# A change to a kernel

A Trainium2 kernel in raw Bass. Each change is traced through the code before it is run; then its result is given, and at the end why.

## The inputs

From the reference program:

~~~python
D_MODEL = 1024
BATCH = 1
SEQ = 1024
DEPTH = 2
N_META = 16
N_A_LAYERS = DEPTH // 2
N_B_LAYERS = DEPTH - N_A_LAYERS
POOL_WINDOWS = (2, 4, 8, 16)
N_POOL_GROUPS = len(POOL_WINDOWS)
POOL_GROUP_DIM = D_MODEL // N_POOL_GROUPS
HEAD_DIM = 64
N_Q_HEADS = D_MODEL // HEAD_DIM
N_KV_HEADS = max(1, N_Q_HEADS // 8)
GROUP = N_Q_HEADS // N_KV_HEADS
ATTN_DIM = N_Q_HEADS * HEAD_DIM
KV_DIM = N_KV_HEADS * HEAD_DIM
WINDOW = 128
BLOCK = 128
N_BUCKETS = 32
MAX_DISTANCE = 128
D_FF = (((8 * D_MODEL + 2) // 3 + 255) // 256) * 256
EPS = 1e-6
PAD_FRONT = (-N_META) % BLOCK
DEPTH_2 = 1
D_MIX = D_MODEL
D_A = D_MIX // 2
D_B = D_MIX - D_A
HEAD_A = 64
G_A = D_A // HEAD_A
HEAD_B = 64
H_B = D_B // HEAD_B
CHUNK = 128
DECAY_RANK = 64
ICLR_RANK = 64
LN_EPS = 1e-5
GN_EPS = 64e-5
ALPHA = (2 * DEPTH_2) ** 0.25
BETA = (8 * DEPTH_2) ** -0.25
N_COLS_A = 3 * D_A
N_COLS_B = 4 * D_B + DECAY_RANK + ICLR_RANK
N_COLS = N_COLS_A + N_COLS_B
_drawn_inputs = setup_inputs
def setup_inputs(seed=0):
    out = dict(first_inputs(seed))
    for name, value in second_inputs(seed + 1).items():
        if name != "x":
            out[name + "_2"] = value
    return out
def setup_inputs(seed=0):
    import zlib
    import numpy as np
    out = dict(_drawn_inputs(seed))
    spreads = {}
    factors = {'b_k': 24.984,
     'b_q': 3.522,
     'sinks': 8.0,
     'ln_v_g_2': 6.254,
     'ln_v_b_2': 28.554,
     'w_up_2': 4.854,
     'k_k_2': 25.876,
     'gn_g_2': 8.0,
     'gn_b_2': 42.921,
     'ln_b_2': 2.858,
     'b_spatial_2': 3.606}
    for name, (base, spread) in spreads.items():
        noise = np.random.default_rng([zlib.crc32(name.encode()), seed]).standard_normal(out[name].shape)
        drawn = base * np.exp(spread * noise) if base else spread * noise
        out[name] = __import__('jax').numpy.asarray(drawn.astype(out[name].dtype))
    for name, factor in factors.items():
        out[name] = (out[name] * factor).astype(out[name].dtype)
    return out
~~~

## The kernel

This version passes the check below. Parts that the changes do not touch are left out, as marked.

~~~python
import concourse.bass as bass
from concourse import mybir
from contextlib import ExitStack, contextmanager
from itertools import count, groupby
f32 = mybir.dt.float32
f32r = mybir.dt.float32r
ALU = mybir.AluOpType
ACT = mybir.ActivationFunctionType
P = 128
D = 1024
KC = D // P
SEQ = 1024
META = 16
NT = SEQ // P
TOK = META + SEQ
# ... lines 16 to 19 left out
HEADS = 16
KVH = 2
HD = 64
# ... lines 23 to 32 left out
C_MPREV = C_MBAND + 4 * META
C_HOT = C_MPREV + 4 * META
# ... lines 35 to 55 left out
def constants():
# ... lines 57 to 69 left out
    for u in range(C_DIST):
        d = 2 * P - 1 - u
        if 0 <= d < P:
# ... lines 73 to 76 left out
            c[b, C_HOT + u] = 1
        else:
            c[32, C_HOT + u] = 1
    same = (s // CHUNK) == (t // CHUNK)
# ... lines 81 to 95 left out
    for f in range(4):
        heads = 2 * f + i[:, None] // HD == np.arange(8)[None, :]
        c[:, C_IND + 8 * f:C_IND + 8 * (f + 1)] = heads
        c[0:8, C_BACK + P * f:C_BACK + P * (f + 1)] = heads.T
    return c
def rows_of(vector, n=P):
    return vector.rearrange("(a n) -> a n", a=1).broadcast_to([n, vector.shape[0]])
def lay_out(inputs):
# ... lines 104 to 121 left out
    a["cst"] = constants()
    return a
class Builder:
    def __init__(self, nc, ctx, ins, out):
        self.nc, self.ctx, self.ins, self.out = nc, ctx, ins, out
        self.eps = self.sb(ctx, "eps", [P, 1])
        self.ident = self.sb(ctx, "identity", [P, P])
        self.scopes = []
        self.Y = self.sb(ctx, "Y", [P, NT + 1, D])
        self.res = [nc.dram_tensor(f"residual{i}", [TOK, D], f32, kind="Internal").ap() for i in range(4)]
    def sb(self, ctx, name, shape, dt=f32, side="left"):
        return ctx.enter_context(self.nc.sbuf_tensor(name, shape, dt, side=side))
    def ps(self, ctx, name, shape, dt=f32):
        return ctx.enter_context(self.nc.psum_tensor(name, shape, dt))
    def sem(self, ctx, name):
        handle = ctx.enter_context(self.nc.semaphore(name))
        self.scopes[-1].append(handle)
        return handle
# ... lines 140 to 155 left out
    def alloc_x(self, ctx, name, tokens, side="left"):
        self.XH = self.sb(ctx, name + "XH", [P, KC, tokens], f32r, side)
        self.XL = self.sb(ctx, name + "XL", [P, KC, tokens], f32r, side)
def linker(eng, sem):
    n = [0]
    def link(ins):
        n[0] += 1
# ... lines 163 to 169 stand in the diff
    BANDS = C_MBAND - C_BAND
    XS = 6
    with b.stage() as ctx:
        cst = b.sb(ctx, "pool_constants", [P, C_HOT])
        xin = b.sb(ctx, "xin", [P, XS, D])
# ... lines 175 to 187 left out
        pt = b.ps(ctx, "pt", [P, KC, P])
        mx = b.ps(ctx, "mx", [P, 2, D])
        tp = b.ps(ctx, "pool_tp", [P, KC, P])
        loaded = [b.sem(ctx, f"pool_x{i}") for i in range(XS)]
# ... lines 192 to 197 stand in the diff
            return slice(TILES_META[t][0], TILES_META[t][0] + TILES_META[t][1])
        with nc.Block() as block:
            @block.sync
            def _(sp):
                def load(t):
# ... lines 203 to 205 left out
                    sp.dma_start(xin[0:rows(t), t % XS], residual(t)).then_inc(loaded[t % XS], 16)
                def keep(t):
                    sp.wait_ge(s["x"], t + 1)
                    sp.dma_start(store[cols(t), :], b.Y[0:rows(t), t]).then_inc(s["stored"], 16)
                load(0)
                load(1)
                sp.dma_start(cst[:, :], ins["cst"][:, 0:C_HOT]).then_inc(s["bands"], 16)
                sp.dma_start(gmix[:, :], ins["gains_mix"]).then_inc(s["weights"], 16)
                sp.dma_start(wraw[:, :, :], ins["pool_w"][0].rearrange("g (k p) d -> p (g k) d", p=P)).then_inc(s["weights"], 16)
                sp.dma_start(scale[:, :], rows_of(ins["pool_scale"][0])).then_inc(s["weights"], 16)
                load(2)
                sp.dma_start(gpost[:, :], rows_of(post_gain)).then_inc(s["gains"], 16)
                load(3)
                sp.dma_start(gpre[:, :], rows_of(pre_gain)).then_inc(s["gains"], 16)
# ... lines 220 to 233 stand in the diff
                    if t >= 3:
                        pool.wait_ge(s["pt"], t - 1)
                    src = cst[0:rows(t), C_BAND:C_MBAND] if t else cst[0:META, C_MBAND:C_HOT]
                    pool.tensor_scalar(bs[0:rows(t), t % 3, 0:src.shape[1]], src, st[0:rows(t), 2, t:t + 1], None, ALU.mult).then_inc(s["bs"], 1)
            @block.scalar
            def _(act):
                act.wait_ge(s["eps"], 1)
                def square(t, src, slot, row, total, root):
# ... lines 242 to 244 left out
                    act.activation(st[0:r, row + 1, t:t + 1], st[0:r, row, t:t + 1], ACT.Sqrt, bias=b.eps[0:r], scale=1.0 / D).then_inc(s[root], 1)
# ... lines 246 to 250 left out
                for k in range(N + 5):
# ... lines 252 to 269 left out
                    if 0 <= t < N:
                        act.wait_ge(s["tp"], t + 1)
                        act.activation(b.XH[:, :, cols(t)], tp[:, :, 0:rows(t)], ACT.Copy).then_inc(s["xh"], 1)
# ... lines 273 to 275 left out
            def _(dve):
# ... lines 277 to 281 left out
                for k in range(N + 5):
                    t = k - 5
                    if 0 <= t < N:
                        dve.wait_ge(s["xh"], t + 1)
                        dve.tensor_tensor(b.XL[:, :, cols(t)], tp[:, :, 0:rows(t)], b.XH[:, :, cols(t)].bitcast(f32), ALU.subtract).then_inc(s["xl"], 1)
# ... lines 287 to 298 left out
                    if 0 <= t < N:
# ... lines 300 to 303 left out
                        if t >= 2:
                            dve.wait_ge(s["tp"], t - 1)
# ... lines 306 to 309 left out
                    if k == 0:
                        dve.wait_ge(s["weights"], 48)
                        for c in range(2 * G):
                            dve.scalar_tensor_tensor(wraw[:, c], wraw[:, c], gmix[:, c:c + 1], scale[:, 256 * (c // 2):256 * (c // 2 + 1)], ALU.mult, ALU.mult).then_inc(s["wg"], 1)
                        for g in range(G):
                            dve.wait_ge(s["wh"], g + 1)
# ... lines 316 to 321 stand in the diff
                    for i in range(n):
                        pe.matmul(mx[:, 1, 0:512], xin[:, 1, 0:P], xin[:, 1, 0:512], start=True, stop=True)
                pe.wait_ge(loaded[1], 16)
                warm(2)
                pe.wait_ge(s["bands"], 16)
                for k in range(N + 4):
                    if k < N:
# ... lines 329 to 338 left out
                                rp = rows(k - 1)
                                c0 = G * rp + g * META
                                last = pe.matmul(pt[:, f, 0:META], xin[0:rp, (k - 1) % XS, f * P:(f + 1) * P], bs[0:rp, (k - 1) % 3, c0:c0 + META],
                                                 start=False, stop=True, skip_group_check=True)
# ... lines 343 to 353 stand in the diff
                        for f in range(KC):
                            last = pe.transpose(tp[:, f, 0:r], xn[0:r, t % 2, f * P:(f + 1) * P], b.ident[0:r, 0:r])
                        last.then_inc(s["tp"], 1)
                    t = k - 1
# ... lines 358 to 372 left out
class Tail:
    STEPS = 5
    def __init__(self, b, ctx, name, tiles, residual, store, post_gain, pre_gain=None, modulate=None, cols=None,
                 ready=None, junk=None, loads=2, slots=2, lag_2=2, lag_h=3, lag_l=None):
        self.b, self.tiles, self.residual, self.store = b, tiles, residual, store
        self.post_gain, self.pre_gain, self.modulate = post_gain, pre_gain, modulate
        self.loads, self.slots, self.N = loads, slots, len(tiles)
        self.lag_2, self.lag_h, self.lag_l = lag_2, lag_h, lag_l or slots + 2
        self.cols = cols or (lambda t: slice(tiles[t][0], tiles[t][0] + tiles[t][1]))
        self.ready = ready or (lambda eng, t: None)
        self.rx = b.sb(ctx, name + "rx", [P, loads, D])
        self.junk = junk if junk is not None else b.sb(ctx, name + "junk", [P, D])
        self.xn = b.sb(ctx, name + "xn", [P, 2, D])
        self.gpost = b.sb(ctx, name + "gpost", [P, D])
        self.gpre = b.sb(ctx, name + "gpre", [P, D]) if pre_gain is not None else None
        self.scale = b.sb(ctx, name + "scale", [P, D]) if modulate else None
        self.shift = b.sb(ctx, name + "shift", [P, D]) if modulate else None
        self.st = b.sb(ctx, name + "st", [P, 6, 9])
        self.tp = b.ps(ctx, name + "tp", [P, slots, KC, P])
        names = [f"rx{i}" for i in range(loads)] + ["gains", "ss1", "sd1", "r1", "xg", "x", "ss2", "sd2", "r2", "xn", "tp", "xh", "xl", "stored"]
        self.s = {n: b.sem(ctx, name + n) for n in names}
    def load_gains(self, sp):
        s = self.s["gains"]
        sp.dma_start(self.gpost[:, :], rows_of(self.post_gain)).then_inc(s, 16)
        self.gains = 16
        if self.gpre is not None:
            sp.dma_start(self.gpre[:, :], rows_of(self.pre_gain)).then_inc(s, 16)
            self.gains += 16
        if self.modulate:
            sp.dma_start(self.scale[:, :], rows_of(self.modulate[0])).then_inc(s, 16)
            sp.dma_start(self.shift[:, :], rows_of(self.modulate[1])).then_inc(s, 16)
            self.gains += 32
    def load(self, sp, t):
# ... lines 406 to 408 left out
        sp.dma_start(self.rx[0:r, t % self.loads], self.residual(t)).then_inc(self.s[f"rx{t % self.loads}"], 16)
    def keep(self, sp, t):
        c, r = self.tiles[t]
        sp.wait_ge(self.s["x"], t + 1)
        sp.dma_start(self.store[c:c + r, :], self.b.Y[0:r, t]).then_inc(self.s["stored"], 16)
    def sync(self, sp):
        ahead = self.loads - 1
        for t in range(ahead):
            self.load(sp, t)
        for t in range(self.N):
            if t + ahead < self.N:
                self.load(sp, t + ahead)
            self.keep(sp, t)
        sp.wait_ge(self.s["stored"], 16 * self.N)
    def gpsimd(self, pool):
        s, Y, xn = self.s, self.b.Y, self.xn
        for k in range(self.N + self.lag_2):
            if k < self.N:
                t, r = k, self.tiles[k][1]
                pool.wait_ge(s[f"rx{t % self.loads}"], 16 * (t // self.loads + 1))
                pool.wait_ge(s["xg"], t + 1)
                pool.tensor_tensor(Y[0:r, t], Y[0:r, t], self.rx[0:r, t % self.loads], ALU.add).then_inc(s["x"], 1)
            if k >= self.lag_2 and self.modulate:
                t = k - self.lag_2
                r = self.tiles[t][1]
                pool.wait_ge(s["r2"], t + 1)
                pool.tensor_tensor(xn[0:r, t % 2], xn[0:r, t % 2], self.shift[0:r], ALU.add).then_inc(s["xn"], 1)
    def _square(self, act, t, row, total, root):
# ... lines 437 to 439 left out
        act.activation(st[0:r, row + 1, t:t + 1], st[0:r, row, t:t + 1], ACT.Sqrt, bias=self.b.eps[0:r], scale=1.0 / D).then_inc(self.s[root], 1)
    def scalar(self, act, k):
# ... lines 442 to 445 left out
        if 0 <= k - lag < self.N and not self.modulate:
# ... lines 447 to 449 left out
            if self.gpre is None:
                r = self.tiles[t][1]
                act.wait_ge(s["r2"], t + 1)
                if t >= 2:
                    act.wait_ge(s["tp"], t - 1)
                act.activation(self.xn[0:r, t % 2], self.b.Y[0:r, t], ACT.Copy, scale=self.st[0:r, 5, t:t + 1]).then_inc(s["xn"], 1)
        if 0 <= k - self.lag_h < self.N:
            t = k - self.lag_h
            act.wait_ge(s["tp"], t + 1)
            act.activation(self.b.XH[:, :, self.cols(t)], self.tp[:, t % self.slots, :, 0:self.tiles[t][1]], ACT.Copy).then_inc(s["xh"], 1)
    def vector(self, dve, k):
# ... lines 461 to 472 left out
        if 0 <= k - self.lag_l < self.N:
# ... lines 474 to 476 left out
            dve.tensor_tensor(self.b.XL[:, :, o], self.tp[:, t % self.slots, :, 0:r], self.b.XH[:, :, o].bitcast(f32), ALU.subtract).then_inc(s["xl"], 1)
        if self.lag_2 > 1:
            self._second(dve, k - self.lag_2)
    def _second(self, dve, t):
# ... lines 481 to 484 left out
        if self.modulate:
            dve.wait_ge(s["x"], t + 1)
            if t >= 2:
                dve.wait_ge(s["tp"], t - 1)
            dve.tensor_tensor(xn[0:r, t % 2], Y[0:r, t], self.scale[0:r], ALU.mult).then_inc(s["r2"], 1)
        else:
            dve.wait_ge(s["sd2"], t + 1)
            dve.reciprocal(st[0:r, 5, t:t + 1], st[0:r, 4, t:t + 1]).then_inc(s["r2"], 1)
            if self.gpre is not None:
                dve.wait_ge(s["r2"], t + 1)
                if t >= 2:
                    dve.wait_ge(s["tp"], t - 1)
                dve.scalar_tensor_tensor(xn[0:r, t % 2], Y[0:r, t], st[0:r, 5, t:t + 1], self.gpre[0:r], ALU.mult, ALU.mult).then_inc(s["xn"], 1)
    def tensor(self, pe, t):
        r = self.tiles[t][1]
        pe.wait_ge(self.s["xn"], t + 1)
        if t >= self.slots:
            pe.wait_ge(self.s["xl"], t - self.slots + 1)
        for f in range(KC):
            last = pe.transpose(self.tp[:, t % self.slots, f, 0:r], self.xn[0:r, t % 2, f * P:(f + 1) * P], self.b.ident[0:r, 0:r])
        last.then_inc(self.s["tp"], 1)
def ffn_stage(b, name, layer, tiles, slices, tail_lag, make_tail):
    nc, ins = b.nc, b.ins
# ... lines 508 to 514 left out
    with b.stage() as ctx:
# ... lines 516 to 530 left out
        s_piece = [b.sem(ctx, f"{name}piece{i}") for i in range(PIECES)]
        s = {n: b.sem(ctx, name + n) for n in ("rg", "ru", "rd", "ghi", "uhi", "dhi", "glo", "ulo", "dlo", "unit", "silu", "mul", "hh", "hl", "down", "acc", "zero")}
# ... lines 533 to 754 left out
    def sync(self, sp, m):
        pass
    def gpsimd(self, pool):
        pass
# ... lines 759 to 762 left out
    def vector(self, dve, m):
        pass
    def tensor(self, pe, m):
        pass
PIECES = KC // 2
def project_features(b, name, chunks, small, evac_act, evac_dve=None, raws=3, guests=(), banks=4, within=False):
# ... lines 769 to 781 left out
    with b.stage(within) as ctx:
# ... lines 783 to 786 left out
        s = {n: b.sem(ctx, name + n) for n in ("r0", "r1", "r2", "small", "gains", "gained", "hi", "lo", "unit", "act", "dve")}
        for guest in guests:
            guest.units = s
        s_piece = [b.sem(ctx, f"{name}piece{i}") for i in range(PIECES)]
# ... lines 791 to 911 left out
def project_tokens(b, name, weights, parts, small, evac, on_act=False, slots=2, raws=3, make_tail=None, order=None, side=None):
    order = order or list(range(parts))
    LAG = 3
    with b.stage() as ctx:
# ... lines 916 to 919 left out
        s = {n: b.sem(ctx, name + n) for n in ("r0", "r1", "r2", "k0", "k1", "small", "hi", "lo", "unit", "out")}
# ... lines 921 to 923 left out
        with b.nc.Block() as block:
# ... lines 925 to 1009 left out
            def _(pe):
# ... lines 1011 to 1031 left out
                            product(c, t, k)
                        if tail and c == parts - 1 and t >= LAG:
                            tail.tensor(pe, t - LAG)
                if side:
                    side.tensor(pe)
# ... lines 1037 to 1080 stand in the diff
        Y = b.Y[:, :, :].rearrange("p t d -> p (t d)")
        self.acc = Y[:, 0:3 * D]
        self.w = [Y[:, 3 * D * (1 + i):3 * D * (2 + i)] for i in range(2)]
        self.cc = b.sb(ctx, "cc", [P, KC])
        self.cs = b.sb(ctx, "cs", [P, KC])
        self.ones = b.sb(ctx, "ada_ones", [P, 1])
        self.pm = b.ps(ctx, "ada_ps", [1, 2, 512])
        self.s = {n: b.sem(ctx, "ada_" + n) for n in ("c", "cs", "zero", "bias", "w0", "w1", "sum", "mm", "row", "out")}
    def sync(self, sp, m):
        ins, s = self.b.ins, self.s
        if m == 0:
            sp.dma_start(self.cc[:, :], ins["c_2"]).then_inc(s["c"], 16)
        if m == 1:
            sp.wait_ge(s["zero"], 1)
            sp.dma_start(self.acc[0:1, :], ins["b_ada_2"].rearrange("(a n) -> a n", a=1)).then_inc(s["bias"], 16)
        if 1 <= m <= KC:
            k = m - 1
            if k >= 2:
                sp.wait_ge(s["sum"], k - 1)
            sp.dma_start(self.w[k % 2], ins["w_ada_2"][P * k:P * (k + 1), :]).then_inc(s[f"w{k % 2}"], 16)
        if m == self.end:
            sp.wait_ge(s["row"], 6)
            sp.dma_start(self.rows, self.w[0][0:1, :]).then_inc(s["out"], 16)
            sp.wait_ge(s["out"], 16)
    def gpsimd(self, pool):
        pool.memset(self.acc, 0.0).then_inc(self.s["zero"], 1)
        pool.memset(self.ones[:, :], 1.0).then_inc(self.s["zero"], 1)
# ... lines 1108 to 1110 left out
    def vector(self, dve, m):
        s = self.s
        if 1 <= m <= KC:
            k = m - 1
            if k == 0:
                dve.wait_ge(s["cs"], 1)
                dve.wait_ge(s["bias"], 16)
            dve.wait_ge(s[f"w{k % 2}"], 16 * (k // 2 + 1))
            if k:
                dve.wait_ge(s["sum"], k)
            dve.scalar_tensor_tensor(self.acc, self.w[k % 2], self.cs[:, k:k + 1], self.acc, ALU.mult, ALU.add).then_inc(s["sum"], 1)
        if m == self.end:
            for c in range(6):
                dve.wait_ge(s["mm"], c + 1)
                dve.tensor_scalar(self.w[0][0:1, 512 * c:512 * (c + 1)], self.pm[:, c % 2], 1.0 if c // 2 == 1 else 0.0, None, ALU.add).then_inc(s["row"], 1)
    def tensor(self, pe, m):
        s = self.s
        if m == self.end:
            pe.wait_ge(s["zero"], 2)
            pe.wait_ge(s["sum"], KC)
            for c in range(6):
                if c >= 2:
                    pe.wait_ge(s["row"], c - 1)
                pe.matmul(self.pm[:, c % 2], self.ones[:, :], self.acc[:, 512 * c:512 * (c + 1)], start=True, stop=True).then_inc(s["mm"], 1)
class KeyValueGuest(Guest):
    def __init__(self, b, ctx, KT, VT, V):
        self.b, self.KT, self.VT, self.V = b, KT, VT, V
        self.tv = b.ps(ctx, "turned_values", [P, 4, P])
        self.kv = b.sem(ctx, "kv_made")
        self.s = {n: b.sem(ctx, "kv_" + n) for n in ("zero", "dup", "turned", "moved")}
        self.keys = 6
    def sync(self, sp, m):
        if m == 4:
            sp.wait_ge(self.kv, self.keys)
            sp.wait_ge(self.s["zero"], 3)
            sp.dma_start(self.KT[HD:P, 0, :], self.KT[0:HD, 0, :]).then_inc(self.s["dup"], 16)
            sp.dma_start(self.KT[0:HD, 1, :], self.KT[HD:P, 1, :]).then_inc(self.s["dup"], 16)
        if m == 8:
            sp.wait_ge(self.s["dup"], 32)
    def gpsimd(self, pool):
        zero = self.s["zero"]
        pool.memset(self.KT[0:HD, 0, 0:PAD], 0.0).then_inc(zero, 1)
        pool.wait_ge(zero, 1)
        pool.memset(self.KT[HD:P, 1, 0:PAD], 0.0).then_inc(zero, 1)
        pool.wait_ge(zero, 2)
        pool.memset(self.VT[:, 0:PAD], 0.0).then_inc(zero, 1)
        pool.wait_ge(zero, 3)
    def tensor(self, pe, m):
        if m == 4:
            pe.wait_ge(self.kv, self.keys + 3)
            pe.wait_ge(self.s["zero"], 3)
        if 4 <= m < 7:
            if m > 4:
                pe.wait_ge(self.s["moved"], m - 4)
            for i in range(3):
                t = 3 * (m - 4) + i
                last = pe.transpose(self.tv[:, i], self.VT[:, P * t:P * (t + 1)], self.b.ident[:, :])
            last.then_inc(self.s["turned"], 1)
    def vector(self, dve, m):
        if 4 <= m < 7:
            dve.wait_ge(self.s["turned"], m - 3)
            dve.tensor_copy(self.V[:, 3 * (m - 4):3 * (m - 3), :], self.tv[:, 0:3]).then_inc(self.s["moved"], 1)
def attention_stage(b, KT, V, QT, bias_rows, sinks):
# ... lines 1174 to 1176 left out
    with b.stage() as ctx:
# ... lines 1178 to 1182 left out
        tp = b.ps(ctx, "attn_tp", [P, 2, 4, P])
        op = b.ps(ctx, "op", [P, 2, 512])
        s = {n: b.sem(ctx, "attn_" + n) for n in ("qk", "max", "nm", "dm", "exp", "es", "den", "rd", "pn", "tp", "pT", "pv", "xh", "xl", "mask")}
        U = NT * NP
# ... lines 1187 to 1190 left out
        with nc.Block() as block:
            @block.tensor
            def _(pe):
                for k in range(LAST):
# ... lines 1195 to 1205 left out
                    if 3 <= k < U + 3:
# ... lines 1207 to 1210 left out
                        for e in range(2):
                            for j in range(2):
                                last = pe.transpose(tp[:, u % 2, 2 * e + j], pr[:, u % 4, e, P * j:P * (j + 1)], b.ident[:, :])
                        last.then_inc(s["tp"], 1)
# ... lines 1215 to 1226 left out
            def _(dve):
                for k in range(LAST):
                    if k < U:
                        n, p, _ = unit(k)
                        i = k % 4
                        if k == U - NP:
                            dve.wait_ge(s["max"], 2 * k)
                            dve.memset(bias_rows[:, :, 0:PAD], NEG).then_inc(s["mask"], 1)
# ... lines 1235 to 1238 left out
                        for e in range(2):
                            h = 2 * p + e
                            dve.tensor_tensor_reduce(out=lg[:, k % 3, e], in0=qk[:, k % 2, e, 0:2 * P], in1=bias_rows[:, h], scale=1.0, scalar=sinks[:, h:h + 1],
# ... lines 1242 to 1244 left out
                        dve.tensor_tensor(dm[:, i], sinks[:, 2 * p:2 * p + 2], m[:, i], ALU.subtract).then_inc(s["dm"], 1)
# ... lines 1246 to 1254 left out
                    if k >= 5:
# ... lines 1256 to 1258 left out
                        o = (slice(None), p, slice(P * n, P * (n + 1)))
                        dve.tensor_tensor(b.XL[o], op[:, u % 2, 0:P], b.XH[o].bitcast(f32), ALU.subtract).then_inc(s["xl"], 1)
            @block.gpsimd
            def _(pool):
                for u in range(U):
                    i = u % 4
                    pool.wait_ge(s["rd"], u + 1)
                    share = rden[:, i].rearrange("p (e o) -> p e o", o=1).broadcast_to([P, 2, 2 * P])
                    pool.tensor_tensor(pr[:, i], pr[:, i], share, ALU.mult).then_inc(s["pn"], 1)
            @block.scalar
            def _(act):
                for k in range(1, LAST):
                    if k < U + 1:
# ... lines 1272 to 1274 left out
                        if u >= 4:
                            act.wait_ge(s["tp"], u - 3)
                        for e in range(2):
                            act.activation(pr[:, i, e], lg[:, u % 3, e], ACT.Exp, bias=nm[:, i, e:e + 1], accum_out=rsum[:, i, e:e + 1]).then_inc(s["exp"], 1)
# ... lines 1279 to 1281 left out
                    if 3 <= k < U + 3:
                        u = k - 3
                        act.wait_ge(s["tp"], u + 1)
                        if u >= 2:
                            act.wait_ge(s["pv"], u - 1)
                        act.activation(pT[:, u % 2], tp[:, u % 2], ACT.Copy).then_inc(s["pT"], 1)
                    if 4 <= k < U + 4:
                        u = k - 4
# ... lines 1290 to 1296 stand in the diff
        V = b.sb(ctx, "V", [P, NT + 1, P])
        QT = b.sb(ctx, "QT", [P, KC, SEQ])
        bias_rows = b.sb(ctx, "bias_rows", [P, HEADS, 2 * P])
        sinks = b.sb(ctx, "sinks_rows", [P, HEADS])
        with b.stage() as c2:
            VT = b.sb(c2, "VT", [P, P * (NT + 1)])
            bq = b.sb(c2, "bq", [P, KC])
            bq8 = b.sb(c2, "bq8", [P, KC])
            bk = b.sb(c2, "bk", [P, 1])
            bv = b.sb(c2, "bv", [P, 1])
            gq = b.sb(c2, "gains_q", [P, KC])
            gkv = b.sb(c2, "gains_kv", [P, KC])
            s_bq = b.sem(c2, "q_bias")
            all_tokens = SLICES_SEQ + [(SEQ, META)]
            chunks = [(ins["w_k"].rearrange("(k p) f -> p k f", p=P), all_tokens, gkv[:, :]),
# ... lines 1312 to 1318 stand in the diff
                cols = slice(P + c0, P + c0 + w) if c0 < SEQ else slice(PAD, P)
                if m == 0:
                    act.activation(KT[0:HD, 0, cols], bank[0:HD], ACT.Identity, bias=bk[0:HD]).then_inc(kvg.kv, 1)
                    act.activation(KT[HD:P, 1, cols], bank[HD:P], ACT.Identity, bias=bk[HD:P]).then_inc(kvg.kv, 1)
                    act.wait_ge(kvg.kv, 2 * n + 2)
                    return None
                if m == 1:
                    act.activation(VT[:, cols], bank, ACT.Identity, bias=bv[:, :]).then_inc(kvg.kv, 1)
# ... lines 1327 to 1331 left out
                return act.activation(QT[:, m - 2, c0:c0 + w], bank, ACT.Identity, bias=bq8[:, m - 2:m - 1], scale=HD ** -0.5)
            small = [(gkv[:, :], ins["gains_kv"]), (gq[:, :], ins["gains_q"]),
                     (bq[:, :], ins["b_q"]), (bk[:, :], ins["b_k"]), (bv[:, :], ins["b_v"])]
            project_features(b, "w_q_", chunks, small, evac, guests=(kvg, bias, ada))
        attention_stage(b, KT, V, QT, bias_rows, sinks)
    with b.stage() as ctx:
        bo = b.sb(ctx, "bo", [P, D])
        project_tokens(b, "w_o_", ins["w_o"][0], 2, [(bo[:, :], rows_of(ins["b_o"][0]))],
                       lambda dve, c, t, bank: dve.tensor_tensor(b.Y[:, t, 512 * c:512 * (c + 1)], bank, bo[:, 512 * c:512 * (c + 1)], ALU.add),
                       raws=2, make_tail=lambda c2, ready: Tail(
                           b, c2, "p2", TILES_SEQ, lambda t: residual_out[META + P * t:META + P * (t + 1), :], x1,
                           ins["norm_mix_post"][1], ins["norm_ffn_pre"][1], ready=ready))
class SpatialGate:
    def __init__(self, b, ctx, U, V, G):
        self.b, self.U, self.V, self.G = b, U, V, G
        self.sq = b.sb(ctx, "sq", [P, NT, DA])
        self.gv = b.sb(ctx, "gv", [P, DA])
        self.bv = b.sb(ctx, "bv_ln", [P, DA])
        self.ws = b.sb(ctx, "ws", [P, GA, P])
        self.bs = b.sb(ctx, "bs", [P, GA])
        self.eps = b.sb(ctx, "ln_eps", [P, 1])
        self.st = b.sb(ctx, "ln_st", [P, 5, NT * GA])
        self.vm = b.ps(ctx, "vm", [P, 4, 512])
        self.s = {n: b.sem(ctx, "gmlp_" + n) for n in ("in", "mask", "eps", "sq", "sd", "vn", "mm", "o", "ug", "chain")}
    def sync(self, sp):
        ins, s_in = self.b.ins, self.s["in"]
        sp.dma_start(self.gv[:, :], rows_of(ins["ln_v_g_2"].rearrange("g d -> (g d)"))).then_inc(s_in, 16)
        sp.dma_start(self.bv[:, :], rows_of(ins["ln_v_b_2"].rearrange("g d -> (g d)"))).then_inc(s_in, 16)
        sp.dma_start(self.ws[:, :, :], ins["w_spatial_2"]).then_inc(s_in, 16)
        sp.dma_start(self.bs[:, :], ins["b_spatial_2"]).then_inc(s_in, 16)
    def gpsimd(self, pool):
        s = self.s
        pool.memset(self.eps[:, :], 1e-5).then_inc(s["eps"], 1)
        pool.wait_ge(s["chain"], 3)
        pool.tensor_tensor(self.sq[:, :, :], self.V, self.V, ALU.mult).then_inc(s["sq"], 1)
        pool.wait_ge(s["in"], 64)
        pool.affine_select(out=self.ws[:, :, :], in_=self.ws[:, :, :], compare_op=ALU.is_ge, fill=0.0, base=0,
                           pattern=[[0, GA], [1, P]], channel_multiplier=-1).then_inc(s["mask"], 1)
    def scalar(self, act, c):
        if c == 1:
            act.wait_ge(self.s["eps"], 1)
            act.wait_ge(self.s["chain"], 4)
            act.activation(self.st[:, 3], self.st[:, 2], ACT.Sqrt, bias=self.eps[:, :], scale=1.0 / HD).then_inc(self.s["sd"], 1)
    def vector(self, dve, c, out):
        s, st, U, V = self.s, self.st, self.U, self.V
        grp = lambda x: x.rearrange("p t (g d) -> p (t g) d", d=HD)
        row = lambda x, i: x[:, i].rearrange("p (g o) -> p g o", o=1).broadcast_to([P, NT * GA, HD])
        tiles = lambda x: x[:, :].rearrange("p (o f) -> p o f", o=1).broadcast_to([P, NT, DA])
# ... lines 1380 to 1403 left out
    def tensor(self, pe):
        s = self.s
        pe.wait_ge(s["mask"], 1)
        pe.wait_ge(s["vn"], 1)
        for g in range(GA):
            if g >= 4:
                pe.wait_ge(s["o"], g - 3)
            pe.matmul(self.vm[:, g % 4], self.ws[:, g], self.V[:, :, HD * g:HD * (g + 1)], start=True, stop=True).then_inc(s["mm"], 1)
def gmlp_stage(b):
    U = b.Y[:, 0:4].rearrange("p a (t f) -> p (a t) f", f=DA)
    V = b.Y[:, 4:8].rearrange("p a (t f) -> p (a t) f", f=DA)
    with b.stage() as ctx:
        G = b.sb(ctx, "G", [P, NT, DA])
# ... lines 1417 to 1420 left out
class GateGuest(Guest):
    ORDER = [16] + list(range(4, 8)) + list(range(0, 4)) + list(range(8, 16))
    def __init__(self, b, ctx, PB, tris, out_a, bonus_out, gate_out):
# ... lines 1424 to 1438 left out
        self.eps = b.sb(ctx, "kk_eps", [P, 1])
        self.gp = b.ps(ctx, "gates_ps", [P, 5, 512])
        self.s = {n: b.sem(ctx, "gates_" + n) for n in (
# ... lines 1442 to 1459 left out
    def sync(self, sp, m):
        ins, s = self.b.ins, self.s
        if m == 1:
            sp.dma_start(self.up[0:HD], ins["w_up_2"]).then_inc(s["in"], 16)
            sp.dma_start(self.up[HD:P], ins["a_up_2"]).then_inc(s["in"], 16)
            sp.dma_start(self.w0, rows_of(ins["w0_2"])).then_inc(s["in"], 16)
            for i, n in enumerate(("a0_2", "k_k_2", "k_a_2", "r_k_2")):
                sp.dma_start(self.cols[:, i], ins[n]).then_inc(s["in"], 16)
            sp.dma_start(self.ind[:, :], ins["cst"][:, C_IND2:C_BACK2]).then_inc(s["in"], 16)
            sp.dma_start(self.back[:, :], ins["cst"][:, C_BACK2:C_RATE]).then_inc(s["in"], 16)
            sp.dma_start(self.tris[:, :, :], ins["cst"][:, C_RATE:C_ALL].rearrange("p (a t) -> p a t", a=2)).then_inc(s["in"], 16)
            sp.dma_start(self.blk[:, :], ins["cst"][:, C_BLK:C_BLK + P]).then_inc(s["in"], 16)
# ... lines 1472 to 1485 left out
    def gpsimd(self, pool):
        pool.memset(self.eps[:, :], 1e-12).then_inc(self.s["eps"], 1)
    def scalar_step(self, act, m):
# ... lines 1489 to 1492 left out
        if 2 <= m < 6:
# ... lines 1494 to 1497 left out
            for h in range(2):
                act.activation(self.a[:, c, 512 * h:512 * (h + 1)], gp[:, 2 * h + 1], ACT.Sigmoid, bias=cols[:, 0, c:c + 1]).then_inc(s["rate"], 1)
# ... lines 1500 to 1502 left out
        if 4 <= m < 8:
            c = m - 4
            act.wait_ge(s["eps"], 1)
# ... lines 1506 to 1508 left out
            act.activation(self.sd, gp[:, 4, 0:256], ACT.Sqrt, bias=self.eps[:, :]).then_inc(s["sd"], 1)
# ... lines 1510 to 1623 left out
def recurrent_inputs(b, PB, tris, out_a, bonus_out, gate_out):
    ins = b.ins
    with b.stage() as ctx:
        W = SEQ + 1
# ... lines 1628 to 1630 left out
        s_zero, s_diff = b.sem(ctx, "shift_zero"), b.sem(ctx, "shift_diff")
# ... lines 1632 to 1653 left out
class Marks:
    def __init__(self, sem, names):
        self.sem, self.names, self.n = sem, names, 0
    def mark(self, ins, name):
        assert self.names[self.n % len(self.names)] == name, (self.names[self.n % len(self.names)], name)
        self.n += 1
        ins.then_inc(self.sem, 1)
    def wait(self, eng, t, name):
        if t >= 0:
            eng.wait_ge(self.sem, t * len(self.names) + self.names.index(name) + 1)
def recurrence_stage(b, PB, kk, ab, lw, tris, later):
    nc, ins = b.nc, b.ins
    H = CHUNK
    LV = 6
    HL = 2 * (LV - 1)
    r, k, v = (PB[:, 4 * i:4 * i + 4] for i in range(3))
    with b.stage() as ctx:
        cst = b.sb(ctx, "masks", [P, 3 + LV, 2, H])
# ... lines 1672 to 1686 left out
        S = b.sb(ctx, "S", [P, 4, H])
# ... lines 1688 to 1692 left out
        s_in, s_c, s_later = b.sem(ctx, "rec_in"), b.sem(ctx, "rec_const"), b.sem(ctx, "rec_later")
        def marks(name, names):
            return Marks(b.sem(ctx, "rec_" + name), names)
# ... lines 1696 to 1738 left out
        with nc.Block() as block:
            @block.sync
            def _(sp):
                src = ins["cst"][:, C_TRIX64:C_END].rearrange("p (l t) -> p l t", t=H)
                for i in range(2):
                    sp.dma_start(cst[:, :, i], src).then_inc(s_in, 16)
# ... lines 1745 to 1748 left out
            def _(pool):
                pool.memset(S[:, :, :], 0.0).then_inc(s_c, 1)
                pool.wait_ge(s_in, 32)
# ... lines 1752 to 1938 left out
            def _(pe):
# ... lines 1940 to 2092 left out
                pe.wait_ge(s_in, 32)
# ... lines 2094 to 2130 left out
def recurrent_output(b, PB, bv, later, gates):
    nc, ins = b.nc, b.ins
    y, gated = PB[:, 0:4], PB[:, 12:16]
    with b.stage() as ctx:
# ... lines 2135 to 2137 left out
        eps = b.sb(ctx, "gn_eps", [P, 1])
# ... lines 2139 to 2142 left out
        s = {n: b.sem(ctx, "gn_" + n) for n in ("in", "eps", "mm", "dve", "act", "sq", "rs", "aff", "sum", "out", "gates")}
        units = [("mean", i) for i in range(8)] + [("var", i) for i in range(2)] + [("back", i) for i in range(8)]
        def emptied(eng, u):
            if units[u][0] == "var":
                eng.wait_ge(s["act"], units[u][1] + 1)
            else:
                eng.wait_ge(s["dve"], units[u][1] + (9 if units[u][0] == "back" else 1))
        def sl(i):
            return i % 4, slice(512 * (i // 4), 512 * (i // 4 + 1))
        with nc.Block() as block:
            @block.sync
            def _(sp):
                sp.dma_start(blk[:, :], ins["cst"][:, C_BLK:C_BLK + P]).then_inc(s["in"], 16)
                sp.dma_start(ind[:, :, :], ins["cst"][:, C_IND:C_BACK].rearrange("p (f h) -> p f h", h=8)).then_inc(s["in"], 16)
                sp.dma_start(back[:, :, :], ins["cst"][0:8, C_BACK:C_TRIX64].rearrange("h (f p) -> h f p", p=P)).then_inc(s["in"], 16)
# ... lines 2158 to 2161 left out
            def _(pool):
                pool.memset(eps[:, :], 64e-5).then_inc(s["eps"], 1)
# ... lines 2164 to 2185 left out
            def _(act):
                act.wait_ge(s["eps"], 1)
# ... lines 2188 to 2192 left out
                for i in range(2):
                    act.wait_ge(s["mm"], 8 + i + 1)
                    act.activation(sd[:, i, 0], pp[0:8, i % 4], ACT.Sqrt, bias=eps[0:8, :], scale=1.0 / HD).then_inc(s["act"], 1)
                for i in range(8):
                    c, t = sl(i)
                    act.wait_ge(s["dve"], 8 + i + 1)
                    act.activation(y[:, c, t], y[:, c, t], ACT.Identity, bias=cols[:, 1, c:c + 1], scale=cols[:, 0, c:c + 1]).then_inc(s["aff"], 1)
# ... lines 2200 to 2222 left out
def join_stage(b, PB, out_a):
    nc = b.nc
    gate = PB[:, 12:16]
    with b.stage() as ctx:
        a = b.sb(ctx, "out_a_in", [P, 2, DA])
        tp = b.ps(ctx, "join_tp", [P, 2, 4, P])
        s_a = [b.sem(ctx, f"join_a{i}") for i in range(2)]
        s_tp, s_h, s_l, s_gh, s_gl = (b.sem(ctx, "join_" + n) for n in ("tp", "h", "l", "gh", "gl"))
        with nc.Block() as block:
# ... lines 2232 to 2247 left out
            def _(act):
                for t in range(NT):
# ... lines 2250 to 2253 left out
                    act.activation(b.XH[:, 0:4, P * t:P * (t + 1)], tp[:, t % 2], ACT.Copy).then_inc(s_h, 1)
            @block.vector
            def _(dve):
                for t in range(NT):
# ... lines 2258 to 2263 left out
                    dve.tensor_tensor(b.XL[o], tp[:, t % 2], b.XH[o].bitcast(f32), ALU.subtract).then_inc(s_l, 1)
class FinalTail:
    STEPS = 3
    ALPHA = 2 ** 0.25
    def __init__(self, b, ctx, x, out, ready):
        self.b, self.x, self.out, self.ready = b, x, out, ready
        self.rx = b.sb(ctx, "fin_x", [P, 2, D])
        self.z = b.sb(ctx, "fin_z", [P, 3, D])
        self.g = b.sb(ctx, "fin_g", [P, D])
        self.be = b.sb(ctx, "fin_b", [P, D])
        self.eps = b.sb(ctx, "fin_eps", [P, 1])
        self.st = b.sb(ctx, "fin_st", [P, NT, 2, 6])
        self.mv = b.sb(ctx, "fin_mv", [P, NT, 2])
        self.sd = b.sb(ctx, "fin_sd", [P, 3, NT])
        self.s = {n: b.sem(ctx, "fin_" + n) for n in ("x0", "x1", "gb", "eps", "z", "st", "mv", "sd", "rs", "shift", "c", "n", "o", "out")}
    def load_gains(self, sp):
        sp.dma_start(self.g[:, :], rows_of(self.b.ins["ln_g_2"])).then_inc(self.s["gb"], 16)
        sp.dma_start(self.be[:, :], rows_of(self.b.ins["ln_b_2"])).then_inc(self.s["gb"], 16)
    def sync(self, sp):
        s = self.s
        for t in range(NT + 3):
            if t < NT:
                if t >= 2:
                    sp.wait_ge(s["z"], t - 1)
                sp.dma_start(self.rx[:, t % 2], self.x[P * t:P * (t + 1), :]).then_inc(s[f"x{t % 2}"], 16)
            if t >= 3:
                u = t - 3
                sp.wait_ge(s["o"], u + 1)
                sp.dma_start(self.out[0, P * u:P * (u + 1), :], self.b.Y[:, u]).then_inc(s["out"], 16)
        sp.wait_ge(s["out"], 16 * NT)
    def gpsimd(self, pool):
        s, Y = self.s, self.b.Y
        pool.memset(self.eps[:, :], 1e-5).then_inc(s["eps"], 1)
        pool.wait_ge(s["gb"], 32)
        for t in range(NT):
            pool.wait_ge(s["n"], t + 1)
            pool.tensor_tensor(Y[:, t], Y[:, t], self.be[:, :], ALU.add).then_inc(s["o"], 1)
    def scalar(self, act, k):
        s = self.s
        if k == 0:
            act.wait_ge(s["eps"], 1)
        if k < NT:
            act.wait_ge(s["mv"], k + 1)
            act.activation(self.sd[:, 0, k:k + 1], self.mv[:, k, 1:2], ACT.Sqrt, bias=self.eps[:, :]).then_inc(s["sd"], 1)
        if 1 <= k < NT + 1:
            t = k - 1
            act.wait_ge(s["shift"], t + 1)
            act.activation(self.z[:, t % 3], self.z[:, t % 3], ACT.Identity, bias=self.sd[:, 2, t:t + 1], scale=self.sd[:, 1, t:t + 1]).then_inc(s["c"], 1)
# ... lines 2312 to 2335 left out
    def tensor(self, pe, t):
        pass
def second_block(b, x4, ada_rows, right):
    nc, ins = b.nc, b.ins
    gate = ada_rows[0, 2 * D:3 * D]
    out_a = nc.dram_tensor("out_a", [P, NT, DA], f32, kind="Internal").ap()
    gmlp_stage(b)
    left = ExitStack()
    PB = b.sb(left, "PB", [P, NB, SEQ])
    bonus_out = nc.dram_tensor("bonus", [P, 4, SEQ], f32, kind="Internal").ap()
    gate_out = nc.dram_tensor("gates", [P, 3, SEQ], f32, kind="Internal").ap()
# ... lines 2347 to 2356 left out
    with ExitStack() as right:
# ... lines 2358 to 2361 left out
        project_tokens(b, "w_out_", ins["w_out_2"], 2, [(gate_rows, rows_of(gate))],
                       lambda dve, c, t, bank: dve.tensor_tensor(b.Y[:, t, 512 * c:512 * (c + 1)], bank, gate_rows[:, 512 * c:512 * (c + 1)], ALU.mult),
                       make_tail=lambda ctx, ready: FinalTail(b, ctx, x4, b.out, ready))
def program(nc, ins, out):
    with ExitStack() as ctx:
        b = Builder(nc, ctx, ins, out)
# ... lines 2368 to 2379 stand in the diff
                b, ctx, "p3", TILES_SEQ, lambda t: x3[P * t:P * (t + 1), :], x4, ins["norm_ffn_post"][1], modulate=(scale1, shift), lag_2=1, lag_h=3, lag_l=4, ready=ready))
            second_block(b, x4, ada_rows, first)
def kernel(**inputs):
    import concourse.bacc as bacc
# ... lines 2384 to 2386 left out
    ins = {n[3:]: nc.dram_tensor(n, a.shape, mybir.dt.from_np(a.dtype), kind="ExternalInput").ap() for n, a in arrays.items()}
# ... lines 2388 to 2391 left out
~~~

## The check

Each version is built for the chip and then run in the instruction-level simulator with its race detector on. The run must end, and the outputs must be finite and agree with the reference within bounds. A version can fail by a data race, a semaphore race, a deadlock, NaN or inf, wrong values, a read of memory that it has not written, or a refusal by the build. The simulator fills memory that was never written with NaN and refuses most reads of bytes that still belong to an earlier tile.

## Change 1, to the kernel above

~~~diff
--- before.py
+++ after.py
@@ -163,7 +163,7 @@
         ins.then_inc(sem, 1)
         eng.wait_ge(sem, n[0])
     return link
-def pool_stage(b, residual, store, post_gain, pre_gain):
+def pool_stage(b, residual, store, post_gain, pre_gain, bias):
     nc, ins = b.nc, b.ins
     G = len(POOLS)
     N = len(TILES_META)
@@ -192,6 +192,7 @@
         s = {n: b.sem(ctx, "pool_" + n) for n in (
             "bands", "weights", "gains", "eps", "wg", "wh", "wl", "sq", "sd", "rs", "bs", "pt", "ph", "pl", "mx",
             "ss1", "sd1", "r1", "xg", "x", "ss2", "sd2", "r2", "xn", "tp", "xh", "xl", "stored")}
+        bias.begin(ctx, tp[0:HEADS, 0:3].rearrange("p f t -> p (f t)"))
         def rows(t):
             return TILES_META[t][1]
         def cols(t):
@@ -220,14 +221,18 @@
                 sp.dma_start(b.ident[:, :], ins["cst"][:, C_ID:C_ID + P]).then_inc(s["gains"], 16)
                 load(4)
                 load(5)
+                bias.sync_inputs(sp)
                 for t in range(N):
                     if t + XS < N:
                         load(t + XS)
                     keep(t)
+                    bias.sync_table(sp, t)
                 sp.wait_ge(s["stored"], 16 * N)
+                bias.sync_end(sp)
             @block.gpsimd
             def _(pool):
                 pool.memset(b.eps[:, :], EPS).then_inc(s["eps"], 1)
+                bias.gpsimd(pool)
                 pool.wait_ge(s["bands"], 16)
                 for t in range(N):
                     pool.wait_ge(s["rs"], t + 1)
@@ -316,6 +321,8 @@
                             dve.tensor_tensor(wL[:, 2 * g:2 * g + 2], wraw[:, 2 * g:2 * g + 2], wH[:, 2 * g:2 * g + 2].bitcast(f32), ALU.subtract).then_inc(s["wl"], 1)
                     if k + 2 < N:
                         inverted(k + 2)
+                    if k == 1:
+                        bias.vector(dve)
             @block.tensor
             def _(pe):
                 def warm(n):
@@ -343,11 +350,14 @@
                         last.then_inc(s["pt"], 1)
                         if k == 0:
                             warm(3)
+                        if k == 1:
+                            bias.tensor(pe)
                     t = k - 4
                     if 0 <= t < N:
                         r = rows(t)
                         if t == 0:
                             pe.wait_ge(s["gains"], 48)
+                            bias.emptied(pe)
                         pe.wait_ge(s["xn"], t + 1)
                         if t:
                             pe.wait_ge(s["xl"], t)
@@ -1037,44 +1047,59 @@
                 if tail:
                     for t in range(NT - LAG, NT):
                         tail.tensor(pe, t)
-class BiasGuest(Guest):
+class BiasTable:
     W = 3 * P
-    def __init__(self, b, ctx, bias_rows, sinks):
-        self.b, self.bias_rows, self.sinks = b, bias_rows, sinks
+    PART = 2
+    def __init__(self, b):
+        self.b = b
         self.table = b.nc.dram_tensor("bias_table", [HEADS, P, self.W], f32, kind="Internal").ap()
+    def begin(self, ctx, pb):
+        b = self.b
         self.rel = b.sb(ctx, "rel", [33, HEADS])
         self.hot = b.sb(ctx, "hot", [33, self.W])
         self.g = b.sb(ctx, "bias_by_offset", [HEADS, self.W])
-        self.pb = b.ps(ctx, "pb", [HEADS, 512])
-        self.s_in, self.s_neg, self.s_g, self.s_ge, self.s_out, self.s_read = (
-            b.sem(ctx, n) for n in ("bias_in", "bias_neg", "bias_g", "bias_ge", "bias_out", "bias_read"))
-    def sync(self, sp, m):
-        ins, table = self.b.ins, self.table
-        if m == 0:
-            sp.dma_start(self.rel[0:32, :], ins["rel_bias"]).then_inc(self.s_in, 16)
-            sp.dma_start(self.hot[:, :], ins["cst"][0:33, C_HOT:C_HOT + self.W]).then_inc(self.s_in, 16)
-            sp.dma_start(self.sinks[:, :], rows_of(ins["sinks"][0])).then_inc(self.s_in, 16)
-        if m == 3:
-            sp.wait_ge(self.s_ge, 1)
-            sp.dma_start(table, self.g[:, :].rearrange("h (o w) -> h o w", o=1).broadcast_to([HEADS, P, self.W])).then_inc(self.s_out, 16)
-        if m == 7:
-            sp.wait_ge(self.s_out, 16)
-            skew = bass.AP(tensor=table.tensor, offset=P - 1, ap=[[self.W - 1, P], [P * self.W, HEADS], [1, 2 * P]])
-            sp.dma_start(self.bias_rows[:, :, :], skew).then_inc(self.s_read, 16)
-        if m > 7 and m == self.end:
-            sp.wait_ge(self.s_read, 16)
+        self.pb = pb
+        self.s_in, self.s_neg, self.s_g, self.s_ge, self.s_out = (b.sem(ctx, n) for n in ("bias_in", "bias_neg", "bias_g", "bias_ge", "bias_out"))
+    def sync_inputs(self, sp):
+        ins = self.b.ins
+        sp.dma_start(self.rel[0:32, :], ins["rel_bias"]).then_inc(self.s_in, 16)
+        sp.dma_start(self.hot[:, :], ins["cst"][0:33, C_HOT:C_HOT + self.W]).then_inc(self.s_in, 16)
+    def sync_table(self, sp, t):
+        if t < HEADS // self.PART:
+            if t == 0:
+                sp.wait_ge(self.s_ge, 1)
+            heads = slice(self.PART * t, self.PART * (t + 1))
+            copies = self.g[heads, :].rearrange("h (o w) -> h o w", o=1).broadcast_to([self.PART, P, self.W])
+            sp.dma_start(self.table[heads], copies).then_inc(self.s_out, 16)
+    def sync_end(self, sp):
+        sp.wait_ge(self.s_out, 16 * (HEADS // self.PART))
     def gpsimd(self, pool):
         pool.memset(self.rel[32:33, :], NEG).then_inc(self.s_neg, 1)
-        pool.wait_ge(self.s_neg, 1)
-    def tensor(self, pe, m):
-        if m == 1:
-            pe.wait_ge(self.s_in, 48)
-            pe.wait_ge(self.s_neg, 1)
-            pe.matmul(self.pb[:, 0:self.W], self.rel[:, :], self.hot[:, :], start=True, stop=True).then_inc(self.s_g, 1)
-    def vector(self, dve, m):
-        if m == 1:
-            dve.wait_ge(self.s_g, 1)
-            dve.tensor_copy(self.g[:, :], self.pb[:, 0:self.W]).then_inc(self.s_ge, 1)
+    def tensor(self, pe):
+        pe.wait_ge(self.s_in, 32)
+        pe.wait_ge(self.s_neg, 1)
+        pe.matmul(self.pb, self.rel[:, :], self.hot[:, :], start=True, stop=True).then_inc(self.s_g, 1)
+    def vector(self, dve):
+        dve.wait_ge(self.s_g, 1)
+        dve.tensor_copy(self.g[:, :], self.pb).then_inc(self.s_ge, 1)
+    def emptied(self, pe):
+        pe.wait_ge(self.s_ge, 1)
+class BiasGuest(Guest):
+    PART = 4
+    def __init__(self, b, ctx, table, bias_rows, sinks):
+        self.b, self.table, self.bias_rows, self.sinks = b, table, bias_rows, sinks
+        self.s_in, self.s_read = (b.sem(ctx, n) for n in ("sinks_in", "bias_read"))
+    def sync(self, sp, m):
+        W = BiasTable.W
+        if m == 0:
+            sp.dma_start(self.sinks[:, :], rows_of(self.b.ins["sinks"][0])).then_inc(self.s_in, 16)
+        if 5 <= m < 5 + HEADS // self.PART:
+            h = self.PART * (m - 5)
+            skew = bass.AP(tensor=self.table.tensor, offset=P * W * h + P - 1, ap=[[W - 1, P], [P * W, self.PART], [1, 2 * P]])
+            sp.dma_start(self.bias_rows[:, h:h + self.PART, :], skew).then_inc(self.s_read, 16)
+        if m == self.end:
+            sp.wait_ge(self.s_read, 16 * (HEADS // self.PART))
+            sp.wait_ge(self.s_in, 16)
 class AdaGuest(Guest):
     def __init__(self, b, ctx, rows, end):
         self.b, self.rows, self.end = b, rows, end
@@ -1290,7 +1315,7 @@
                         n, p, _ = unit(u)
                         act.wait_ge(s["pv"], u + 1)
                         act.activation(b.XH[:, p, P * n:P * (n + 1)], op[:, u % 2, 0:P], ACT.Copy).then_inc(s["xh"], 1)
-def layer1_mixer(b, residual_out, x1, ada_rows):
+def layer1_mixer(b, residual_out, x1, ada_rows, bias_table):
     ins = b.ins
     with b.stage() as ctx:
         KT = b.sb(ctx, "KT", [P, KVH, P * (NT + 1)])
@@ -1312,7 +1337,7 @@
                       (ins["w_v"].rearrange("(k p) f -> p k f", p=P), all_tokens, gkv[:, :])]
             chunks += [(ins["w_q"][0][m], SLICES_SEQ, gq[:, :]) for m in range(KC)]
             kvg = KeyValueGuest(b, c2, KT, VT, V)
-            bias = BiasGuest(b, c2, bias_rows, sinks)
+            bias = BiasGuest(b, c2, bias_table.table, bias_rows, sinks)
             bias.end = len(chunks)
             ada = AdaGuest(b, c2, ada_rows, len(chunks) - 1)
             def evac(act, m, n, c0, w, bank, _, u):
@@ -2368,12 +2393,13 @@
         meta, x = ins["meta_tokens"], ins["x"]
         with ExitStack() as first:
             b.alloc_x(first, "b1", TOK, "right")
-            pool_stage(b, lambda t: meta if t == 0 else x[0, P * (t - 1):P * t, :], b.res[0], ins["norm_mix_post"][0], ins["norm_ffn_pre"][0])
+            bias_table = BiasTable(b)
+            pool_stage(b, lambda t: meta if t == 0 else x[0, P * (t - 1):P * t, :], b.res[0], ins["norm_mix_post"][0], ins["norm_ffn_pre"][0], bias_table)
             ffn_stage(b, "f0", 0, TILES_META, SLICES_META, 2, lambda ctx, ready: Tail(
                 b, ctx, "p1", TILES_META, lambda t: b.res[0][TILES_META[t][0]:TILES_META[t][0] + TILES_META[t][1], :], b.res[1], ins["norm_ffn_post"][0], lag_2=1, lag_h=2, lag_l=3,
                 cols=lambda t: slice(P * (t - 1), P * t) if t else slice(SEQ, TOK), ready=ready))
             ada_rows = nc.dram_tensor("ada_rows", [1, 3 * D], f32, kind="Internal").ap()
-            layer1_mixer(b, b.res[1], b.res[2], ada_rows)
+            layer1_mixer(b, b.res[1], b.res[2], ada_rows, bias_table)
             x3, x4 = b.res[2], b.res[3]
             shift, scale1 = (ada_rows[0, D * i:D * (i + 1)] for i in range(2))
             ffn_stage(b, "f1", 1, TILES_SEQ, SLICES_SEQ, 3, lambda ctx, ready: Tail(
~~~

### Trace

1. Hunks in order.
- `pool_stage` gains the argument `bias`.
- `bias.begin(ctx, tp[0:HEADS, 0:3]...)`: new SBUF tensors `rel` [33,16], `hot` [33,384], `g` [16,384] and five semaphores in the pool stage; `pb` becomes a view of `pool_tp`.
- SP: `sync_inputs` after `load(5)`, `sync_table(sp, t)` after each `keep(t)`, `sync_end` after the `stored` wait.
- Pool: memset of `rel[32:33]` after the `eps` memset.
- DVE: `bias.vector` at the end of trip k = 1.
- PE: `bias.tensor` at k = 1; `bias.emptied` before the transposes of t = 0.
- `BiasTable` writes `table` in 8 DMAs; the new `BiasGuest` loads `sinks` and reads `table` in 4 DMAs at m = 5..8; new semaphore `sinks_in`.
- `layer1_mixer` and `program` pass the table along.

2. The view `pb`. `tp` is [128, 8, 128] fp32, 4 KiB per partition, two banks. `tp[0:16, 0:3]` flattened is 384 contiguous columns, 1536 bytes from the start of `tp`. `pt` takes 4 KiB and `mx` 8 KiB, so `tp` starts on a bank boundary and the three fill 16 KiB. The matmul `rel` [33,16] by `hot` [33,384] gives [16,384], inside one bank, as the Trainium skill page "PSUM — Partial Sum Buffer" requires. It has `start=True, stop=True`, and only transposes are printed as other writers of `tp`, so no open accumulation group loses its bits.

3. Does the bias matmul or its copy collide with other users of `tp`? The matmul is issued at PE k = 1. The first transpose into `tp` is at k = 4 (t = 0), behind `pe.wait_ge(self.s_ge, 1)`, and `s_ge` is incremented by the DVE copy itself. The copy waits `s_g >= 1`, incremented on the matmul. ACT reads `tp` after `s["tp"] >= t + 1`, DVE after `s["xh"] >= t + 1`; both follow the transposes of t = 0. The chain matmul, copy, transpose, readers is closed by semaphores at each link.

4. Inputs of the matmul. `rel[0:32]` and `hot` arrive by two DMAs on `s_in`, total 32; PE waits for 32, the full count. The old 48 included `sinks`, which moved to `sinks_in`. `rel[32:33]` comes from the Pool memset, partition 32, disjoint from the DMA's rows, and PE waits `s_neg >= 1`. The removed `pool.wait_ge(self.s_neg, 1)` guarded only the Pool queue; the next Pool work writes `bs` and touches no byte of `rel`. All 33 rows of both operands are written before the read.

5. Deadlock, SP side. `sync_inputs` follows `load(5)`. Slots 0..5 of `xin` are first uses with `XS = 6`; the wait inside `load` is left out (lines 203 to 205). In the loop, N = 9 (meta tile plus 8). Trip t = 0: `load(6)`, `keep(0)` waits `x >= 1`, then `sync_table` waits `s_ge >= 1`. `s_ge` needs DVE k = 1, which needs PE k = 1, which needs `s_in`, issued before the loop. Nothing SP issues after that wait feeds `s_ge`, so SP is released.

6. Deadlock, PE against DVE. DVE blocks at the end of its k = 1 until PE has issued the bias matmul in PE k = 1, right after the `pt` group of tile 1. Does PE up to that point need DVE work from k ≥ 2? PE k = 0 and the front of k = 1 need `bs` of tiles 0 and 1; Pool makes them after `rs >= t + 1`. `inverted(k + 2)` at k = 0 handles tile 2, so `rs` for tiles 0 and 1 precedes or lies within trip k = 0. At PE k = 0 the later parts have t = −4 and t = −1 and are empty. The front of k = 1 overwrites the single `pt`, so it depends on the evacuation of tile 0 (`ph`, `pl`). The DVE trip in which `pl` of tile 0 is issued is in lines 287 to 309, left out. In the passing pipeline PE does `mx` of tile 0 at k = 1 (`t = k - 1`), which fits an evacuation at DVE trip 0 or 1, ahead of `bias.vector`, the last statement of trip 1. The printed lines show no cycle.

7. The opposite direction: `inverted(3)` at DVE k = 1 comes before `bias.vector` and needs ACT's `sd` of tile 3, exactly as before the change; the bias matmul does not lengthen that path into a loop, since its own waits are on SP's early DMAs and Pool's second instruction. PE at k = 4 waits `s_ge`, which DVE reaches at k = 1 without any `tp` count: the printed DVE waits on `tp` are at t ≥ 2 or via `xh` at k ≥ 5.

8. Table writes. `HEADS // PART` = 8, t = 0..7 of 9 trips. t = 0 writes heads 0:2, t = 3 heads 6:8, t = 7 heads 14:16, t = 8 nothing. Destinations are disjoint, each element named once; the source repeats along a zero step in the free dimension, with partitions taken from dim 0, starting at 2t. The Trainium skill page "DMA: Bandwidth & Descriptors" allows a repeating source, and warns that only full counts mean landed data. The only wait on `s_out` is 16 × 8 = 128, the full count. With an outer size of 2 each DMA uses 2 engines, 128 rows per head: far below the descriptor limit. `g` is written once, and the wait at t = 0 precedes all eight issues on SP.

9. Lifetime. `g`, `rel`, `hot` belong to the pool stage; `sync_end` holds SP until all table writes land, before the block ends. The table is read two stages later, by SP, the engine that waited for 128. The removed `sp.wait_ge(self.s_out, 16)` is thereby replaced.

10. Table reads. `len(chunks)` = 2 + 8 = 10, so `end` = 10 and m = 5..8 exist. h = 0, 4, 8, 12. P·W = 49152. Element address: 49152·h + 127 + 383·p + 49152·j + c. Largest, h = 12, j = 3, p = 127, c = 255: 49152·15 + 127 + 48641 + 255 = 49152·15 + 49023, below 49152·16. Per head this equals the old pattern, so values are unchanged. Destinations `bias_rows[:, h:h+4, :]` are disjoint and cover 16 heads.

11. Completion. At m = 10 SP waits `s_read >= 64` and `sinks_in >= 16`, both full counts. The old code used `m > 7 and m == self.end`, so `sync` is called with m = 10. Formerly `sinks` was covered by PE's wait for 48; now the explicit SP wait covers it before `attention_stage` reads it. The base `Guest` supplies empty `gpsimd`, `vector` and `tensor`.

12. Space. The pool stage grows by 64 + 1536 + 1536 = 3136 bytes per partition and five semaphores; its other tensors are left out (lines 175 to 187), so no total can be formed. The projection stage loses these tensors and one PSUM bank.

13. Weighing. No fault follows from the printed lines. The riskiest new access is the reuse of the first bank of `tp` by the bias matmul and copy, closed by `bias.emptied(pe)`, that is `pe.wait_ge(self.s_ge, 1)`, before the first transpose. Remaining doubt lies in the unprinted DVE order of step 6 and the SBUF total of step 12. The version is forecast to pass.

Verdict before the run: it passes the check (chance of passing: 82 in 100).

### Result

The version failed with a data race.

~~~text
RaceCondition: Serialization hazard (Pool instruction with Q7 core 2 writing SBUF partitions 32-47 then Pool instruction with Q7 core 0 writing SBUF partitions 32-47): the earlier instruction is Pool instruction #5 and engine Pool is only synchronized with Pool instructions through #4 when the current instruction issues; two Q7 cores both reading, or both writing, the same 16 SBUF partitions at the same time can corrupt data and hang the Pool engine (seen on trn2 hardware). Make the Pool engine wait for the earlier instruction's completion before it issues the current one.
Earlier instruction:
I-107 :  PL Memset out=[dt.float32@eps_set:[[1, 128], [1, 1]]] mode=Const constant=897988541  update:S[pool_eps]++1
Current instruction:
I-108 :  PL Memset out=[dt.float32@rel_set+512:[[16, 1], [1, 16]]] mode=Const constant=4048155338  update:S[bias_neg]++1
~~~

## Trying a fix

The earlier instruction, I-107, is Pool #5, the memset of `b.eps` on 128 partitions. In it Q7 core 2 writes partitions 32-47. The current one, I-108, is the memset of `rel[32:33, :]`; cores are counted from the operand's start partition, so core 0 writes that row. Pool is synchronized only through #4, because the added `bias.gpsimd(pool)` follows the `eps` memset without a wait. A repair needs `s["eps"] >= 1` between them. The same slip stands behind I-108: the change removed `pool.wait_ge(self.s_neg, 1)`. Neither the `bands` wait nor, by the printed lines, `rs` orders the `rel` memset before the `tensor_scalar` of t = 1, likely 128 rows, where core 2 writes partitions 32-47 of `bs`. That wait must return on Pool's own queue; the waits of PE do not hold Pool.

~~~diff
--- before.py
+++ after.py
@@ -233,4 +233,5 @@
             def _(pool):
                 pool.memset(b.eps[:, :], EPS).then_inc(s["eps"], 1)
+                pool.wait_ge(s["eps"], 1)
                 bias.gpsimd(pool)
                 pool.wait_ge(s["bands"], 16)
@@ -1076,4 +1077,5 @@
     def gpsimd(self, pool):
         pool.memset(self.rel[32:33, :], NEG).then_inc(self.s_neg, 1)
+        pool.wait_ge(self.s_neg, 1)
     def tensor(self, pe):
         pe.wait_ge(self.s_in, 32)
~~~

Each wait counts the single increment of the memset directly before it, so Pool completes `eps`, then `rel`, then starts on `bs`. Neither memset depends on other work, so no cycle can arise, and no memory or semaphore is added. The remaining doubt is a second fault that the first hid: the order of the left-out DVE and PE lines around k = 1, or the sharing of `pool_tp`. The printed semaphores order that sharing, so a pass is likely. Chance of passing: 86 in 100.

The patched version passed the check.

The run confirms that the two waits together clear the check; the patched version was not run on a chip. Both waits order real completions, so the patch cures the fault. No run had one wait alone, so the need for the second is not proven by a run. It rests on reading: the slice `x[0, P * (t - 1):P * t, :]` in `program` gives tile 1 its 128 rows, but the lines that make and raise `rs` are partly left out. Given up is the overlap of the two memsets and of `rel` with `bs`.

## Why change 1 failed

Two Q7 cores writing, or reading, the same 16 partitions at once is a hazard, even on different tensors; that rule comes from the message. The Trainium skill page "GPSIMD Engine Reference" states that consecutive Pool instructions are no barrier between cores. Before the change, the `bs` work behind the `eps` memset also started at partition 0, and a self-wait followed the `rel` memset in a later stage. The message says that such a pair can corrupt data and hang the Pool engine, as seen on trn2 hardware, so a run on a chip could go wrong too.

The trace in hindsight. Step 4 went wrong: "The removed `pool.wait_ge(self.s_neg, 1)` guarded only the Pool queue; the next Pool work writes `bs` and touches no byte of `rel`." It assumed that disjoint bytes make Pool neighbours safe, and it never visited the preceding neighbour, the `eps` memset. The printed code showed the pattern: `KeyValueGuest.gpsimd` waits on `zero` after each memset of disjoint regions, one starting at partition 64, and the old `BiasGuest.gpsimd` waited after the same `rel` memset. Step 13's "No fault follows from the printed lines" falls with step 4. The counts hold on recount: 49152·15 + 49023, 128, 64, 3136 bytes. The doubts of steps 6 and 12 did not show: the patched version leaves those lines unchanged and passes.

To carry over. When a Pool instruction is moved among others, compare it with every earlier and later Pool instruction that no wait or explicit drain covering the earlier one's completion separates from it, not only with the next one. Count the cores from each operand's start partition. Where two different cores would both write, or both read, the same 16 partitions, the later instruction needs a wait or an explicit drain that covers the earlier one's completion, even if the bytes are disjoint. A self-wait on the Pool queue that a change drops needs that same check.
